# A change to a kernel

A Trainium2 kernel in Tile. Each change is traced through the code before it is run; then its result is given, and at the end why.

## The inputs

From the reference program:

~~~python
D_MODEL = 1024
BATCH = 1
SEQ = 512
DEPTH = 2
HEAD_DIM = 64
ROPE_THETA = 10000.0
NORM_EPS = 1e-6
QBLK = 128
A_HEADS = 8
A_KV_HEADS = 2
A_GROUP = A_HEADS // A_KV_HEADS
A_WIDTH = A_HEADS * HEAD_DIM
NSA_BRANCHES = 3
CMP_LEN = 32
CMP_STRIDE = 16
CMP_HIDDEN = 2 * HEAD_DIM
SEL_LEN = 64
SEL_TOPK = 16
A_WINDOW = 512
FORCED_SCORE = 1e4
B_HEADS = 8
B_KV_HEADS = 1
B_GROUP = B_HEADS // B_KV_HEADS
B_WIDTH = B_HEADS * HEAD_DIM
B_WINDOW = 128
C_WIDTH = 512
C_GROUP_CH = 16
C_GROUPS = C_WIDTH // C_GROUP_CH
C_STATE = 64
DT_MIN = 1e-3
DT_MAX = 1e-1
D_FF = 4 * D_MODEL
N_BRANCH = 3
IN_WIDTHS = (A_WIDTH, NSA_BRANCHES * 2 * A_KV_HEADS * HEAD_DIM, NSA_BRANCHES * A_HEADS, B_WIDTH, 2 * B_KV_HEADS * HEAD_DIM, C_WIDTH, N_BRANCH * D_MODEL)
IN_COLS = sum(IN_WIDTHS)
kernel_name = 'hybrid_nsa_swa_s5_block'
~~~

The reference program's inputs, by name, type and shape:

~~~text
x: float32 [1, 512, 1024]
positions: int32 [1, 512]
norm_mix: float32 [2, 1024]
w_in: float32 [2, 1024, 5528]
nsa_cmp_pos: float32 [2, 2, 32, 64]
nsa_cmp_w1: float32 [2, 2, 2048, 128]
nsa_cmp_w2: float32 [2, 2, 128, 64]
swa_sinks: float32 [2, 8]
s5_a_re: float32 [2, 32, 64]
s5_a_im: float32 [2, 32, 64]
s5_log_dt: float32 [2, 32]
s5_b_re: float32 [2, 32, 64, 16]
s5_b_im: float32 [2, 32, 64, 16]
s5_c_re: float32 [2, 32, 16, 64]
s5_c_im: float32 [2, 32, 16, 64]
s5_d: float32 [2, 512]
s5_glu_w: float32 [2, 512, 512]
s5_glu_b: float32 [2, 512]
w_branch_a: float32 [2, 512, 1024]
w_branch_b: float32 [2, 512, 1024]
w_branch_c: float32 [2, 512, 1024]
w_out: float32 [2, 1024, 1024]
norm_mlp: float32 [2, 1024]
w_mlp_up: float32 [2, 1024, 4096]
w_mlp_down: float32 [2, 4096, 1024]
norm_final: float32 [1024]
~~~

## The kernel

This version passes the check below. Parts that the changes do not touch are left out, as marked.

~~~python
import math
from contextlib import ExitStack, contextmanager
import numpy as np
import concourse.bass as bass
import concourse.tile as tile
from concourse import mybir
F32 = mybir.dt.float32
F32R = mybir.dt.float32r
AF = mybir.ActivationFunctionType
OP = mybir.AluOpType
AX = mybir.AxisListType
PSUM = bass.MemoryType.PSUM
DRAM = bass.MemoryType.DRAM
L, S, D = 2, 512, 1024
KT = D // 128
TT = S // 128
NEG = -1e38
STB = 0
PD = 9, 16, 7
NP = 8
EPS = 1e-6
C_MA = 0
C_MB = 512
C_MC = 768
C_IF = 896
C_E = 928
C_SG = 944
C_NSG = 945
C_HPI = 946
C_N = 948
def constants():
    c = np.zeros((128, C_N), np.float32)
    p = np.arange(128)
    later = p[None, :] > p[:, None]
    c[:, C_MA + 384:C_MA + 512] = np.where(later, NEG, 0.0)
    c[:, C_MB:C_MB + 128] = np.where(later, 0.0, NEG)
    c[:, C_MB + 128:C_MB + 256] = np.where(later, NEG, 0.0)
    n = np.arange(32)
    for t in range(TT):
        ok = (16 * n[None, :] + 31 <= 128 * t + p[:, None]) & (n[None, :] < 31)
        c[:, C_MC + 32 * t:C_MC + 32 * t + 32] = np.where(ok, 0.0, NEG)
    c[:, C_IF:C_IF + 32] = (10000.0 ** (-np.arange(32) / 32.0)).astype(np.float32)[None, :]
    for h in range(16):
        c[112 + h, C_E + h] = 1.0
    c[:64, C_SG], c[64:, C_SG] = 1.0, -1.0
    c[:64, C_NSG], c[64:, C_NSG] = -1.0, 1.0
    c[:, C_HPI] = math.pi / 2
    return c
def bcast_rows(ap1d, n):
    return bass.AP(tensor=ap1d.tensor, offset=ap1d.offset, ap=[[0, 128], [1, n]])
class Trunk:
    def __init__(self, ctx, tc, I, out, layers=L, dbg=None):
        self.ctx, self.tc, self.nc, self.I, self.out, self.layers = ctx, tc, tc.nc, I, out, layers
        self.dbg = dbg or {}
        self.bg, self.turned = [], {}
        ent = ctx.enter_context
        self.cp = ent(tc.tile_pool(name="cp", bufs=1))
        self.wp = ent(tc.tile_pool(name="wp", bufs=3))
        self.hp = ent(tc.tile_pool(name="hp", bufs=1))
        self.dr = ent(tc.tile_pool(name="dr", bufs=1, space=DRAM))
    def dump(self, name, ap):
        if name in self.dbg:
            self.nc.sync.dma_start(self.dbg[name], ap)
    @contextmanager
    def after(self, pins):
        with ExitStack() as s:
            for i in pins:
                s.enter_context(self.tc.issue_after(i.ins))
            yield
    def spawn(self, gen, delay=1):
        item = [delay, gen]
        self.bg.append(item)
        return item
    def advance(self, item):
        try:
            item[0] = next(item[1]) or 1
        except StopIteration:
            self.bg.remove(item)
    def tick(self):
        for item in list(self.bg):
            item[0] -= 1
            if item[0] <= 0:
                self.advance(item)
    def drain(self, *items):
        for item in items or list(self.bg):
            while item in self.bg:
                self.advance(item)
    @contextmanager
    def banks(self, **bufs):
        with self.tc.tile_pool(name="ps", bufs=1, reuse_waits="tile", space=PSUM) as p:
            self.ps, self.nb = p, bufs
            yield
    def bank(self, tag):
        return self.ps.tile([128, 512], F32, name="b_" + tag, tag=tag, bufs=self.nb[tag])
    def raw(self, src, a, b):
        raw = self.wp.tile([128, a, b], F32, name="wr", tag="wr", bufs=2)
        self.nc.sync.dma_start(raw, src)
        return raw
    def piece(self, src, a, b, eng=None):
        if eng == "add" or eng == "fill" and self.early:
            return self.split_add(src, self.raw(src, a, b))
        return self.split(self.raw(src, a, b), None if eng == "fill" else eng)
    def split_add(self, src, raw):
        nc = self.nc
        hi = self.wp.tile(raw.shape, F32R, name="wh", tag="wh", bufs=3)
        lo = self.wp.tile(raw.shape, F32R, name="wl", tag="wl", bufs=3)
        nc.scalar.activation(lo, raw, AF.Copy, scale=-1.0)
        nc.scalar.copy(hi, raw)
        nc.gpsimd.dma_start(lo, src, accum_op=OP.add)
        return hi, lo
    def split(self, raw, eng=None):
        nc = self.nc
        hi = self.wp.tile(raw.shape, F32R, name="wh", tag="wh", bufs=3)
        lo = self.wp.tile(raw.shape, F32R, name="wl", tag="wl", bufs=3)
        nc.scalar.copy(hi, raw)
        (eng or nc.vector).tensor_tensor(lo, raw, hi.bitcast(F32), op=OP.subtract)
        return hi, lo
# ... lines 118 to 123 left out
    def setup(self):
# ... lines 125 to 135 left out
        nc.vector.memset(self.hpi, math.pi / 2)
    def reduce_angle(self, pool, ang, n, name):
        nc = self.nc
        k = pool.tile([128, n], F32, name=name + "_k")
        nc.vector.tensor_scalar(k, ang, 1.0 / (2 * math.pi), 12582912.0, op0=OP.mult, op1=OP.add)
        nc.vector.tensor_scalar(k, k, -12582912.0, None, op0=OP.add)
        c1 = 6.28125
        r2 = 2 * math.pi - c1
# ... lines 144 to 153 left out
    def rope_tables(self):
# ... lines 155 to 158 left out
        with self.tc.tile_pool(name="rt", bufs=1) as p:
            pi = p.tile([128, TT], mybir.dt.int32, name="posi")
            nc.sync.dma_start(pi, I["pos"])
            pf = p.tile([128, TT], F32, name="posf")
            nc.vector.tensor_copy(pf, pi)
# ... lines 164 to 205 left out
    def new_h(self):
        self.h = [self.hp.tile([128, KT, S], F32R, name=n, tag=n, bufs=1) for n in ("hh", "hl")]
# ... lines 208 to 231 left out
    def y_pool(self):
        self.yp_cm = self.tc.tile_pool(name="yp", bufs=1, side="right", reuse_waits="tile")
        self.yp = self.yp_cm.__enter__()
    def last_turn(self, tag):
        self.pins = [self.norm_turn(TT - 1, c, self.xlast[c], tag) for c in range(2)][1]
    def norm_turn(self, t, c, xg, tag):
# ... lines 238 to 243 left out
        return nc.scalar.copy(oh, b3), nc.vector.tensor_tensor(ol, b3, oh.bitcast(F32), op=OP.subtract)
    def first_norm(self, pa):
# ... lines 246 to 250 left out
        for t in range(TT):
# ... lines 252 to 255 left out
            elif t < 3:
                raw.append(self.raw(I["wkv01"][0, t - 1], 2, 512))
# ... lines 258 to 264 left out
        def gained(t):
            with self.after(self.pins):
# ... lines 267 to 269 left out
                xg.append([self.norm_half(t, c, r) for c in range(2)])
        def lead(t):
            if t < 2:
                with self.after([self.pow_done]):
                    pre.append(self.split(raw[t], nc.gpsimd))
# ... lines 275 to 277 left out
            if t == STB:
                with self.after(self.pins):
                    init.append(next(steps))
# ... lines 281 to 286 left out
        self.pins = [self.xg_done]
        gained(1)
        init, steps = [], self.s5_init(0, pa)
        with self.after([self.xg_done, self.sq_done]):
            next(steps)
        return lead, pre, init
    def s5_init(self, l, p):
        nc, I = self.nc, self.I
        V = nc.vector
        Q = nc.gpsimd
        self.r8 = self.cp.tile([128, 32], F32, name="r8", tag="r8", bufs=2)
        def t32(name):
            return p.tile([128, 32], F32, name=name)
        aa = p.tile([128, 2, 32], F32, name="s5a")
        Q.dma_start(aa, I["s5a"][l])
        dt = t32("dt")
        Q.dma_start(dt, bcast_rows(I["s5_log_dt"][l], 32))
        nc.scalar.activation(dt, dt, AF.Exp)
        ar, ai = aa[:, 0], aa[:, 1]
        mag, th, cs, sn = t32("mag"), t32("th"), t32("cs"), t32("sn")
        V.tensor_tensor(mag, dt, ar, op=OP.mult)
        nc.scalar.activation(mag, mag, AF.Exp)
        V.tensor_tensor(th, dt, ai, op=OP.mult)
        self.reduce_angle(p, th, 32, "s5")
        G3 = p.tile([128, 3, 6, 32], F32, name="G3", tag="gx", bufs=1)
        GA, GC, GS = (G3[:, i] for i in range(3))
        for k in range(6):
            V.tensor_scalar(GA[:, k], th, 8.0 * 2 ** k, None, op0=OP.mult)
        flat = [x.rearrange("p k g -> p (k g)") for x in (GA, GC, GS)]
        self.reduce_angle(p, flat[0], 192, "g8")
        yield
        self.sincos(p, th, 32, cs, sn, "s5")
        self.sincos(p, flat[0], 192, flat[1], flat[2], "g8")
        PR = p.tile([128, 9, 32], F32, name="PR")
        PI = p.tile([128, 9, 32], F32, name="PI")
        T1, T2 = (p.tile([128, 4, 32], F32, name=n) for n in ("T1", "T2"))
        def cmul(orr, oi, xr, xi, yr, yi, t1, t2, eng=V):
            eng.tensor_tensor(t1, xr, yr, op=OP.mult)
            eng.tensor_tensor(t2, xi, yi, op=OP.mult)
            eng.tensor_tensor(orr, t1, t2, op=OP.subtract)
            eng.tensor_tensor(t1, xr, yi, op=OP.mult)
            eng.tensor_tensor(t2, xi, yr, op=OP.mult)
            eng.tensor_tensor(oi, t1, t2, op=OP.add)
        V.memset(PR[:, 8], 1.0)
        V.memset(PI[:, 8], 0.0)
        V.tensor_tensor(PR[:, 7], mag, cs, op=OP.mult)
        V.tensor_tensor(PI[:, 7], mag, sn, op=OP.mult)
        cmul(PR[:, 6], PI[:, 6], PR[:, 7], PI[:, 7], PR[:, 7], PI[:, 7], T1[:, 0], T2[:, 0])
        b2 = [128, 2, 32]
        cmul(PR[:, 4:6], PI[:, 4:6], PR[:, 6:8], PI[:, 6:8], PR[:, 6:7].to_broadcast(b2), PI[:, 6:7].to_broadcast(b2),
             T1[:, 0:2], T2[:, 0:2])
        b4 = [128, 4, 32]
        cmul(PR[:, 0:4], PI[:, 0:4], PR[:, 4:8], PI[:, 4:8], PR[:, 4:5].to_broadcast(b4), PI[:, 4:5].to_broadcast(b4),
             T1, T2)
        V.tensor_tensor(mag, mag, mag, op=OP.mult)
        V.tensor_tensor(mag, mag, mag, op=OP.mult)
        V.tensor_tensor(self.r8, mag, mag, op=OP.mult)
        co_r, co_i, nr, dn, t1, t2 = (t32(n) for n in ("co_r", "co_i", "nr", "dn", "t1", "t2"))
        V.tensor_tensor(t1, ar, ar, op=OP.mult)
        V.tensor_tensor(t2, ai, ai, op=OP.mult)
        V.tensor_tensor(dn, t1, t2, op=OP.add)
        V.reciprocal(dn, dn)
        V.tensor_scalar(nr, PR[:, 7], -1.0, None, op0=OP.add)
        ni = PI[:, 7]
        V.tensor_tensor(t1, nr, ar, op=OP.mult)
        V.tensor_tensor(t2, ni, ai, op=OP.mult)
        V.tensor_tensor(t1, t1, t2, op=OP.add)
        V.tensor_tensor(co_r, t1, dn, op=OP.mult)
        V.tensor_tensor(t1, ni, ar, op=OP.mult)
        V.tensor_tensor(t2, nr, ai, op=OP.mult)
        V.tensor_tensor(t1, t1, t2, op=OP.subtract)
        V.tensor_tensor(co_i, t1, dn, op=OP.mult)
        yield PR, PI, co_r, co_i, GC, GS, T1, T2, cmul
    def s5_prep(self, l, init=None):
# ... lines 361 to 374 stand in the diff
                V.tensor_copy(s_[:, 1], GS[:, 3 * hl])
                for k in (1, 2):
                    n = 1 << k
                    bs = [128, n, 32]
# ... lines 379 to 385 stand in the diff
                ed = p.tile([128, 8, 16], F32, name="ed", bufs=nl)
                LQ.dma_start(ed, bcast_rows(I["s5_d"][l, q * 128:(q + 1) * 128], 128).rearrange("p (g h) -> p g h", g=8))
                loaded.append((bc, ed))
            LQ = nc.sync
            ZI = p.tile([128, 8, 144], F32, name="ZI")
            nc.scalar.copy(ZI[:, :, 0:128], self.ident[:, None, :].to_broadcast([128, 8, 128]))
            load(0)
            pins.close()
            yield PD[1]
            for q in range(4):
                pins.enter_context(self.after(self.pins))
                gs = slice(8 * q, 8 * q + 8)
                kd = self.dr.tile([16, 15, 8, 16], F32, name=f"kd{l}{q}")
                win_d = self.dr.tile([128, 8, 128], F32, name=f"win{l}{q}")
# ... lines 400 to 405 stand in the diff
                V.tensor_scalar(Y2, Y2, self.nsg, None, op0=OP.mult)
                V.tensor_scalar(ZI[:, :, 128:144], Z1, self.sg, None, op0=OP.mult)
                sh = [128, 8, 16]
                cr_b = co_r[:, gs, None].to_broadcast(sh)
                ci_b = co_i[:, gs, None].to_broadcast(sh)
                XX = p.tile([128, 576], F32, name="XX", tag="gx", bufs=1)[:, 0:512].rearrange("p (a b g h) -> p a b g h", a=2, b=2, g=8)
                X, TX = XX[:, 0], XX[:, 1]
                V.tensor_tensor(X[:, 0], Y1, cr_b, op=OP.mult)
                V.tensor_tensor(TX[:, 0], Y2, ci_b, op=OP.mult)
                V.tensor_tensor(X[:, 1], Y2, cr_b, op=OP.mult)
                V.tensor_tensor(TX[:, 1], Y1, ci_b, op=OP.mult)
                V.tensor_tensor(X[:, 0], X[:, 0], TX[:, 0], op=OP.add)
# ... lines 418 to 450 stand in the diff
                    bk = self.bank("t")
                    for i in range(n):
                        nc.tensor.matmul(bk[:, i * 144:(i + 1) * 144], wp_[:, g0 + i].rearrange("p s h -> p (s h)"), ZI[:, g0 + i], start=True, stop=True)
                    b3 = bk[:, 0:144 * n].rearrange("p (g c) -> p g c", g=n)
                    gn = slice(g0, g0 + n)
                    nc.scalar.copy(wi[:, gn], b3[:, :, 0:128])
                    V.tensor_tensor(ed[:, gn], ed[:, gn], b3[:, :, 128:144], op=OP.add)
# ... lines 458 to 465 stand in the diff
        part = lambda a, kt, ts: a[kt][:, ts] if isinstance(a, list) else a[:, kt, ts]
        banks = [self.bank("mm") for _ in range(TT)]
        ws = {}
        order = [(kp, t) for kp in range(4) for t in range(TT)]
        if lead:
            order[0:2 * TT] = [(kp, t) for a in (0, 2) for kp in range(2) for t in (a, a + 1)]
        for kp, t in order:
            if lead and kp == 0:
                lead(t)
            if kp < len(pre):
                ws[kp] = pre[kp]
            if kp not in ws:
                with self.after(self.turned[0] if lead and kp < 2 else []):
                    ws[kp] = self.piece(src[kp], 2, n, None if lead else eng)
            w = ws[kp]
            ts = slice(t, S, TT) if stride else slice(t * 128, (t + 1) * 128)
            for a, b in ((hh, 0), (hl, 0), (hh, 1)):
                for k in range(2):
                    kt = 2 * kp + k
                    nc.tensor.matmul(banks[t][:, 0:n], part(a, kt, ts), w[b][:, k], start=kt == 0 and b == 0 and a is hh, stop=kt == KT - 1 and b == 1)
            self.tick()
        for t in range(TT):
            evac(t, banks[t])
    def resident(self, pool, src, n=4):
        nc = self.nc
        hi, lo = [], []
        for kp in range(n):
            raw = self.wp.tile([128, 2, 512], F32, name="wr", tag="wr", bufs=2)
            nc.sync.dma_start(raw, src[kp])
            for k in range(2):
                h = pool.tile([128, 512], F32R, name="ah", tag="ah", bufs=self.nres)
                o = pool.tile([128, 512], F32R, name="al", tag="al", bufs=self.nres)
                nc.scalar.copy(h, raw[:, k])
                nc.vector.tensor_tensor(o, raw[:, k], h.bitcast(F32), op=OP.subtract)
                hi.append(h)
                lo.append(o)
        return hi, lo
    def add_x(self, t, c, bank):
        o = self.x[t][:, c * 512:(c + 1) * 512]
        self.nc.vector.tensor_tensor(o, bank, o, op=OP.add)
    def rope(self, pool, ps, t, out, shape):
        nc = self.nc
        n = int(np.prod(shape))
        a = pool.tile([128, *shape, 2, 32], F32, name="ropa", tag="ropa", bufs=1)
        b = pool.tile([128, *shape, 2, 32], F32, name="ropb", tag="ropb", bufs=1)
        for i in range(shape[0]) if len(shape) > 1 else [None]:
            pi, ai, bi = (ps, a, b) if i is None else (ps[:, i], a[:, i], b[:, i])
            p4 = pi.rearrange("p h (two i) -> p h two i", two=2)
            bs = [128, shape[-1], 2, 32]
            nc.vector.tensor_tensor(ai, p4, self.rcos[:, t, None].to_broadcast(bs), op=OP.mult)
            nc.vector.tensor_tensor(bi, p4[:, :, ::-1, :], self.rsin[:, t, None].to_broadcast(bs), op=OP.mult)
        names = " ".join("abc"[:len(shape)])
        a2, b2 = (x.rearrange(f"p {names} two i -> p ({names}) (two i)") for x in (a, b))
        nc.vector.tensor_tensor(out, a2, b2, op=OP.add)
    def mixing(self, l, h):
        tc = self.tc
# ... lines 522 to 531 stand in the diff
                    if l == 0:
                        pa = pool("pa")
                        *start, init = self.first_norm(pa.__enter__())
                    else:
                        start = [lambda t: t == TT - 1 and self.last_turn("y")]
                    self.project_init(l, pj)
                    if l == 0:
                        self.spawn(self.s5_prep(0, init), PD[0])
                    self.project_kv01(l, h, pj, *start)
                    self.project_kv2(l, h, pj)
                    self.project_qb(l, h, pj)
                    self.project_qa(l, h, pj)
# ... lines 544 to 555 stand in the diff
                self.scan_branch(l, h, p, fill, ya, ga, merged)
            with self.banks(mm=8):
                return self.w_out(l)
    def scan_branch(self, l, h, p, fill, ya, ga, merged):
        self.s5_u(l, h, p)
        z = [p.tile([128, 4, S], F32R, name=n, tag=n) for n in ("zh", "zl")]
        scan = self.spawn(self.s5(l, z, p), 2)
        for _ in fill:
            self.tick()
        for _ in self.merge(l, 0, ya, merged, ga):
            self.tick()
        gc, yc = [], None
        for ct in range(KT):
            if scan not in self.bg and yc is None:
                yc = self.glu(l, z, p)
            for _ in self.gate_tile(l, 2, ct, h, gc):
                self.tick()
        self.drain()
        yc = yc or self.glu(l, z, p)
        self.dump(f"yc{l}", yc[0].bitcast(F32))
        self.m = [], []
        for _ in self.merge(l, 2, yc, merged, gc):
            pass
    def q_pools(self, right, pool):
        merged = right.enter_context(pool("mp")).tile([128, KT, S], F32, name="merged")
        self.qp = right.enter_context(pool("qp"))
        return merged
    def s5_u(self, l, h, p):
        u = []
        def evac_u(s, b):
            if s == 0:
                u.append(p.tile([128, 2048], F32, name="u").rearrange("p (g s h) -> p g s h", g=32, s=4))
            self.nc.scalar.copy(u[0][:, :, s, :], b.rearrange("p (g h) -> p g h", g=32))
        self.proj_tok(h, self.I["wu"][l], 512, evac_u, stride=True, eng="add" if l == 0 else None)
        self.u = u[0]
    def s5(self, l, z, p):
        q = [self.s5_quarter(l, i, z, p) for i in range(4)]
        next(q[0])
        yield 2
        next(q[0])
        yield 3
        for i in range(1, 4):
            next(q[i])
            yield 2
            next(q[i - 1])
            yield 3
            next(q[i - 1], None)
            next(q[i])
            yield 3
        yield 3
        next(q[3])
        yield 3
        next(q[3], None)
    def s5_quarter(self, l, q, z, p):
        nc = self.nc
        V = nc.vector
        zh, zl = z
        kd, win_d, m_d, cs_d = self.s5d[q]
        win = p.tile([128, 8, 128], F32, name="win", bufs=1)
        tp = p.tile([128, 8, 8, 16], F32, name="tp", bufs=1)
        cst = p.tile([128, 2, 8, 64], F32, name="cst", bufs=1)
        nc.gpsimd.dma_start(win, win_d)
        nc.gpsimd.dma_start(cst, cs_d)
        win_k = bass.AP(tensor=kd.tensor, offset=kd.offset, ap=[[128, 8], [1920, 16], [1, 1024]])
        nc.gpsimd.dma_start(tp.rearrange("p s g h -> p (s g h)"), win_k)
        cosT, sinS = cst[:, 0], cst[:, 1]
        U = p.tile([128, 8, 64], F32, name="U", bufs=2)
        b = self.bank("t")
        for i in range(4):
            nc.tensor.transpose(b[:, i * 128:(i + 1) * 128], self.u[:, 8 * q + 2 * i:8 * q + 2 * i + 2], self.ident)
        b5 = b.rearrange("p (i c two) -> p i c two", i=4, two=2)
        for par in range(2):
            for hb in range(2):
                f = nc.scalar.copy
                f(U[64 * hb:64 * hb + 64, par::2, :], b5[64 * par:64 * par + 64, :, :, hb])
        yield
        mt = p.tile([128, 8, 128], F32, name="mt", bufs=1)
        nc.gpsimd.dma_start(mt, m_d)
# ... lines 634 to 643 left out
        V.tensor_tensor(A, b13, cosT, op=OP.mult)
        V.tensor_tensor(B, B, sinS, op=OP.mult)
        V.tensor_tensor(A, A, B, op=OP.add)
        for g in range(8):
            r = self.r8[:, 8 * q + g:8 * q + g + 1].to_broadcast([128, 64])
# ... lines 649 to 667 left out
        self.z_done = V.tensor_tensor(zl[:, q], t1, zh[:, q].bitcast(F32), op=OP.subtract)
    def glu(self, l, z, p):
        nc, I = self.nc, self.I
        V = nc.vector
# ... lines 672 to 677 left out
        for cp_ in range(2):
            w = self.piece(I["wglu"][l, cp_], 8, 128)
            for ci in range(2):
                ct = 2 * cp_ + ci
                banks.append(self.bank("mm"))
                for kt in range(4):
                    self.mm3(banks[ct], (w[0][:, 4 * ci + kt], w[1][:, 4 * ci + kt]), (zh[:, kt], zl[:, kt]), kt == 0, kt == 3)
        for ct in range(4):
# ... lines 686 to 694 left out
            V.scalar_tensor_tensor(ol, src, 0.5, oh.bitcast(F32), op0=OP.mult, op1=OP.subtract)
        return zh, zl
    def fill(self, l, h, yb, merged, ga):
        for ct in range(KT):
# ... lines 699 to 701 left out
        yield from self.merge(l, 1, yb, merged, eng="fill")
        for ct in range(KT):
            while self.q_free <= ct:
                yield 0
            yield from self.gate_tile(l, 0, ct, h, ga, "fill")
    def gate(self, l, br, ct, h, eng):
        w = self.piece(self.I["wg"][l, br, ct], 8, 128, eng)
        b = self.bank("mm")
        for kt in range(KT):
            self.mm3(b, (w[0][:, kt], w[1][:, kt]), (h[0][:, kt], h[1][:, kt]), kt == 0, kt == KT - 1)
# ... lines 712 to 714 left out
    def gate_first(self, l, br, ct, h, merged, eng=None):
        b = yield from self.gate(l, br, ct, h, eng)
        self.nc.scalar.activation(merged[:, ct], b, AF.Tanh, scale=0.5)
    def gate_tile(self, l, br, ct, h, out, eng=None):
        t = self.qp.tile([128, S], F32, name=f"gt{ct}", tag="q", bufs=8)
        b = yield from self.gate(l, br, ct, h, eng)
        self.nc.scalar.activation(t, b, AF.Tanh, scale=0.5)
        out.append(t)
    def merge(self, l, br, y, merged, gates=None, eng=None):
        nc, I = self.nc, self.I
        for cp_ in range(4):
            w2 = self.piece(I["wp"][l, br, cp_], 8, 128, eng)
            for ci in range(2):
# ... lines 728 to 739 left out
                if br == 2:
# ... lines 741 to 745 left out
                    nc.vector.scalar_tensor_tensor(ml, merged[:, ct], 0.5, mh.bitcast(F32), op0=OP.mult, op1=OP.subtract)
                    self.m[0].append(mh)
                    self.m[1].append(ml)
    def attend_out(self, pool, bank, y, hts, t):
# ... lines 750 to 759 left out
        nc.vector.tensor_tensor(ol, y32, oh.bitcast(F32), op=OP.subtract)
    def q_stack(self, pool, q4):
        nc = self.nc
        qd = pool.tile([128, 4, 2, 64], F32, name="qd", tag="qd", bufs=2)
        nc.scalar.copy(qd, q4[:, :, None, :].to_broadcast([128, 4, 2, 64]))
        b = self.bank("q")
        for i in range(4):
            nc.tensor.transpose(b[:, i * 128:(i + 1) * 128], qd[:, i].rearrange("p two d -> p (two d)"), self.ident)
# ... lines 768 to 771 left out
        nc.vector.tensor_tensor(ql, b3, qh.bitcast(F32), op=OP.subtract)
        return qh, ql
    def v_split(self, out, ps):
        nc = self.nc
        nc.scalar.copy(out[:, :, 0:64], ps)
        nc.vector.tensor_tensor(out[:, :, 64:128], ps, out[:, :, 0:64].bitcast(F32), op=OP.subtract)
    def p_parts(self, pool, blocks, rows=None):
# ... lines 779 to 784 left out
        if rows is not None:
            nc.vector.tensor_tensor(ph[rows:128], b[rows:128], ph[rows:128].bitcast(F32), op=OP.subtract)
            return ph
        pl = pool.tile([128, 512], F32R, name="ptl", tag="ptl", bufs=2)
        nc.vector.tensor_tensor(pl, b, ph.bitcast(F32), op=OP.subtract)
# ... lines 790 to 816 left out
    def k_parts(self, k, b, t, n=2):
# ... lines 818 to 821 left out
        for h in range(n):
            self.nc.vector.tensor_tensor(o[h][r[1 - h]], b[r[h]], o[h][r[h]].bitcast(F32), op=OP.subtract)
    def project_kv2(self, l, h, p):
        nc = self.nc
        kds = []
        def evac(t, b):
# ... lines 828 to 836 left out
            kds.append(kd)
# ... lines 838 to 843 left out
        self.proj_tok(h, self.I["wkv2"][l], 408, evac, eng="add" if l == 0 else None)
        self.spawn(turn(), 6)
    def project_kv01(self, l, h, p, lead=None, pre=()):
# ... lines 847 to 855 left out
        def evac(t, b):
# ... lines 857 to 862 left out
            kds.append((kd, v0))
# ... lines 864 to 872 left out
        self.proj_tok(h, self.I["wkv01"][l], 512, evac, eng="add" if l == 0 else None, lead=lead, pre=pre)
        self.cmp = self.spawn(turn(), 2)
    def project_qb(self, l, h, p):
        self.proj_tok(h, self.I["wqb"][l], 512, self.evac_q(p, "qb"), eng="add" if l == 0 else None)
    def project_qa(self, l, h, p):
        self.proj_tok(h, self.I["wqa"][l], 512, self.evac_q(p, "qa"))
    def compress(self, l, p):
        nc, I, ck = self.nc, self.I, self.ck
        V = nc.vector
# ... lines 882 to 885 left out
        for j in range(2):
            bh = self.bank("y")
            w1s = []
            def load(w):
                w1 = p.tile([128, 2, 128], F32, name="cw1", tag="cw1", bufs=4)
                nc.sync.dma_start(w1, I["cw1"][l, j, w // 2][:, 2 * (w % 2):2 * (w % 2) + 2])
                w1s.append(w1)
# ... lines 893 to 913 left out
            if j == 0:
# ... lines 915 to 917 left out
                V.tensor_tensor(self.kcst[64:128], bo3[64:128], self.kcst[64:128].bitcast(F32), op=OP.subtract)
            else:
                hd = p.tile([128, 2, 4, 32], F32, name="chd", tag="chd", bufs=1)
                V.tensor_copy(hd, hid[:, :, None, :].to_broadcast([128, 2, 4, 32]))
# ... lines 922 to 926 left out
                for r in (32, 96):
                    o = self.vcst[r:r + 32, :, 0:64]
                    V.tensor_tensor(o, bo3[r:r + 32], o.bitcast(F32), op=OP.subtract)
    def b_parts(self, l, p, yb, t, hg):
        nc = self.nc
        V = nc.vector
        nk = 1 if t == 0 else 2
        P = []
        def scores():
# ... lines 936 to 940 left out
            for i2 in range(2):
                b = self.bank("s")
                Pt = p.tile([128, 2, 256], F32, name="bP", tag="P", bufs=NP)
                P.append(Pt)
# ... lines 945 to 955 left out
            V.tensor_tensor(es, sk, mx, op=OP.subtract)
# ... lines 957 to 967 left out
        def product():
            by = self.bank("y")
            todo = []
            for kb in range(nk):
                ph, pl = self.p_parts(p, [P[i // 2][:, i % 2, kb * 128:kb * 128 + 128] for i in range(4)])
                todo.append((self.vb[:, t + 1 - nk + kb], ph, pl))
                yield 0.6, 0.43
                yield from self.av(by, todo, kb == nk - 1)
            self.attend_out(p, by, yb, 2 * hg, t)
# ... lines 977 to 991 left out
    def a_parts(self, l, p, ya, t, kvh, br):
        nc = self.nc
        V = nc.vector
# ... lines 995 to 1007 left out
        def compressed_scores():
# ... lines 1009 to 1014 left out
            V.scalar_tensor_tensor(u["Pc"], bc[:, 0:128].rearrange("p (h n) -> p h n", h=4), 0.125, mc[:, None].to_broadcast(sh), op0=OP.mult, op1=OP.add)
            yield 0.2, 0.86
        def compressed():
# ... lines 1018 to 1021 left out
            V.tensor_tensor(Pc, Pc, nm[:, 0, :, None].to_broadcast(sh), op=OP.add)
# ... lines 1023 to 1027 left out
            V.tensor_tensor(Pc, Pc, den[:, 0, :, None].to_broadcast(sh), op=OP.mult)
            Pd = p.tile([128, 4, 4, 32], F32, name="aPd", tag="aPd", bufs=1)
            nc.scalar.copy(Pd, Pc[:, :, None, :].to_broadcast([128, 4, 4, 32]))
            u["Pd"] = Pd
        def scores():
            if br == 1:
                u["q"] = self.q_stack(p, self.qa[t][:, 4 * kvh:4 * kvh + 4])
                yield 0.6, 0.43
                m = p.tile([128, 3, 3, 4], F32, name="am", tag="am", bufs=2)
                u["mx"], u["nm"], u["den"] = (m[:, i] for i in range(3))
                u["g"] = self.gates[:, t].rearrange("p (b k i) -> p b k i", b=3, k=2)[:, :, kvh]
                u["Pc"] = p.tile([128, 4, 32], F32, name="aPc", tag="aPc", bufs=2)
                if not joint:
                    yield from compressed_scores()
                    yield from compressed()
            q, g, mx, nm, den = (u[k] for k in ("q", "g", "mx", "nm", "den"))
            for i in range(4):
                b = self.bank("s")
                kk = self.k[br][:, kvh, 0:128 * nk]
                if joint:
                    kk = self.kc1[:, kvh, 0:32 + 128 * nk]
                o = b[:, 0:kk.shape[1]]
                nc.tensor.matmul(o, q[0][:, i], kk, start=True, stop=False)
                nc.tensor.matmul(o, q[1][:, i], kk, start=False, stop=True)
                if joint:
                    V.scalar_tensor_tensor(u["Pc"][:, i], o[:, 0:32], 0.125, mc, op0=OP.mult, op1=OP.add)
                    o = o[:, 32:]
                Pt = p.tile([128, S], F32, name="aP", tag="P", bufs=NP)
                P.append(Pt)
                V.tensor_tensor_reduce(Pt[:, 0:128 * nk], o, self.maskA[:, 512 - 128 * nk:512], scale=0.125, scalar=-1e30,
                                       op0=OP.add, op1=OP.max, accum_out=mx[:, br, i:i + 1])
                yield 0.1 + 0.13 * nk, 0.107 * max(2, nk)
            if joint:
                yield from compressed()
            neg_max(br)
            for i in range(4):
                w = P[i][:, 0:128 * nk]
                nc.scalar.activation(w, w, AF.Exp, bias=nm[:, br, i:i + 1], accum_out=den[:, br, i:i + 1])
            yield 0.1, 0
            inverse(br)
            for i in range(4):
                w = P[i][:, 0:128 * nk]
                V.tensor_scalar(w, w, den[:, br, i:i + 1], g[:, br, i:i + 1], op0=OP.mult, op1=OP.mult)
            yield 0.5 + 0.3 * nk, 0
        def product():
            todo = []
            if br == 1:
                u["by"] = self.bank("y")
                pc = self.p_parts(p, [u["Pd"][:, i].rearrange("p r n -> p (r n)") for i in range(4)], rows=64)
                todo.append((self.vcst[:, kvh], pc, None))
                yield 0.6, 0.43
            else:
                todo = u["todo"]
            u["todo"] = todo
            for kb in range(nk):
                ph, pl = self.p_parts(p, [P[i][:, kb * 128:kb * 128 + 128] for i in range(4)])
                todo.append((self.v[br][:, kvh, kb], ph, pl))
                yield 0.6, 0.43
                yield from self.av(u["by"], todo, br == 2 and kb == nk - 1)
            if br == 2:
                self.attend_out(p, u["by"], ya, 2 * kvh, t)
                yield 1.0, 0
        return scores, product
    def attention(self, l, p, yb, yp, fill):
        nc = self.nc
        self.sk = p.tile([128, 8], F32, name="sk")
        nc.sync.dma_start(self.sk, bcast_rows(self.I["swa_sinks"][l], 8))
        ya = [None, None]
        self.started = False
        debt = 0.0
        def step(gen):
            nonlocal debt
            r = next(gen, None)
            if r is None:
                return False
            debt += 1.15 * r[0] - r[1]
            while debt > 2.0:
                g = next(fill, None)
                if not g:
                    debt = 0.0
                    break
                debt -= g
            return True
        def units():
            for t in range(TT):
                for hg in range(2):
                    yield False, *self.b_parts(l, p, yb, t, hg)
            for t in range(TT):
                for kvh in range(2):
                    for br in (1, 2):
                        if ya[0] is None:
                            ya[:] = [yp.tile([128, 4, S], F32R, name=n, tag=tg) for n, tg in (("yah", "yh"), ("yal", "yl"))]
                        sc, pr = self.a_parts(l, p, ya, t, kvh, br)
                        yield True, sc(), pr()
        prev, self.b_done, was_a = iter(()), False, False
        self.q_free = 0
        left = TT * 6
        self.early = True
        for is_a, sc, pr in units():
            self.b_done = was_a
            if is_a:
                self.q_free = 4 + (4 * TT + 1 - left) // 4
            left -= 1
            self.early = left > 2
            a = b = True
            while a or b:
                a = a and step(sc)
                b = b and step(prev)
            prev, was_a = pr, is_a
        while step(prev):
            pass
        self.q_free = KT
        return ya
    def w_out(self, l):
        nc, I = self.nc, self.I
        self.xp = self.tc.tile_pool(name="xp", bufs=1, reuse_waits="tile")
        xp = self.xp.__enter__()
        self.x = [xp.tile([128, D], F32, name=f"x{t}") for t in range(TT)]
        for t in range(TT):
            src = I["x"][t * 128:(t + 1) * 128] if l == 0 else self.xd[t]
            nc.sync.dma_start(self.x[t], src)
        with self.tc.tile_pool(name="mhl", bufs=1, reuse_waits="tile") as p:
            self.norm_begin(p, I["norm_mlp"][l])
            mh, ml = self.m
            def evac(t, b):
                self.add_x(t, 0, b)
                self.norm_sum(t, 0)
            self.proj_tok(self.m, I["wo"][l, 0], 512, evac)
            self.nres = 8
            wh, wl = self.resident(p, I["wo"][l, 1])
            h = self.new_h()
            for t in range(TT):
                b = self.bank("mm")
                ts = slice(t * 128, (t + 1) * 128)
                def mm(o, a, z):
                    for kt in range(KT):
                        self.mm3(o, (mh[kt][:, ts], ml[kt][:, ts]), (wh[kt][:, a:z], wl[kt][:, a:z]), kt == 0, kt == KT - 1)
                mm(b, 0, 512)
                if t:
                    self.norm_T(t - 1)
                self.add_x(t, 1, b)
                self.norm_sum(t, 1)
            self.norm_last(xp.tile([128, 2, 512], F32, name="xgl"))
        self.dump(f"xm{l}", self.x[0])
        return h
    def mlp(self, l, h):
        nc, I, tc = self.nc, self.I, self.tc
        last = l == self.layers - 1
        low = None if last else "add"
        with tc.tile_pool(name="mlp", bufs=1, reuse_waits="tile") as p, self.banks(mm=7, t=1):
            prep = iter(()) if last else self.s5_prep(l + 1)
            steps = ((0, 2), (0, 5), (1, 1), (1, 3), (1, 6), (2, 1), (2, 3), (2, 6), (3, 1), (3, 3))
            later = []
            for fc in range(4):
                act = []
                for f in range(8):
                    if (fc, f) in steps:
                        next(prep, None)
                    if not later:
                        two = (f, f + 1) if (fc, f) == (0, 0) else (f,)
                        parts = [(self.piece(I["wup"][l, fc * 8 + g], 8, 128, low), self.bank("mm")) for g in two]
                        for a, z in ((0, S - 128), (S - 128, S)) if len(two) > 1 else ((0, S),):
                            for w, b in parts:
                                for kt in range(KT):
                                    if z < S and b is parts[1][1] and kt == 3:
                                        self.last_turn("t")
                                    self.mm3(b[:, a:z], (w[0][:, kt], w[1][:, kt]), (h[0][:, kt, a:z], h[1][:, kt, a:z]), kt == 0, kt == KT - 1)
                        later = [b for w, b in parts]
                    b = later.pop(0)
                    r = p.tile([128, S], F32, name="rel", tag="rel", bufs=3)
                    ah = p.tile([128, S], F32R, name="ah", tag="ah", bufs=16)
                    al = p.tile([128, S], F32R, name="al", tag="al", bufs=16)
                    nc.scalar.activation(r, b, AF.Relu)
                    nc.vector.tensor_tensor(r, b, r, op=OP.mult)
                    self.pins = (nc.scalar.copy(ah, r), nc.vector.tensor_tensor(al, r, ah.bitcast(F32), op=OP.subtract))
                    act.append((ah, al))
                for cc in range(2):
                    if fc == 3 and cc == 1:
                        break
                    banks = [self.bank("mm") for _ in range(TT)]
                    for kp in range(4):
                        w = self.piece(I["wdn"][l, fc, cc, kp], 2, 512, low)
                        for t in range(TT):
                            for k in range(2):
                                f = 2 * kp + k
                                ts = slice(t * 128, (t + 1) * 128)
                                self.mm3(banks[t], (act[f][0][:, ts], act[f][1][:, ts]), (w[0][:, k], w[1][:, k]), f == 0, f == 7)
                    if fc == 3:
                        nrm = self.tc.tile_pool(name="nrm", bufs=1, reuse_waits="tile")
# ... lines 1217 to 1248 left out
            if not last:
                self.y_pool()
                self.norm_last(self.yp.tile([128, 4, S], F32, name="xgl", tag="yh"))
# ... lines 1252 to 1261 left out
def layout(inp):
    f = np.ascontiguousarray
    g = {k: np.asarray(v) for k, v in inp.items()}
    w = g["w_in"].reshape(L, KT, 128, -1)
# ... lines 1266 to 1274 left out
    o["wg"] = f(w[..., 2456:].reshape(L, KT, 128, 3, 8, 128).transpose(0, 3, 4, 2, 1, 5))
# ... lines 1276 to 1279 left out
    o["wup"] = f(g["w_mlp_up"].reshape(L, KT, 128, 32, 128).transpose(0, 3, 2, 1, 4))
# ... lines 1281 to 1308 left out
~~~

## The check

Each version is built for the chip and then run in the instruction-level simulator with its race detector on. The run must end, and the outputs must be finite and agree with the reference within bounds. A version can fail by a data race, a semaphore race, a deadlock, NaN or inf, wrong values, a read of memory that it has not written, or a refusal by the build. The simulator fills memory that was never written with NaN and refuses most reads of bytes that still belong to an earlier tile. Tile gives a tile its slot at its first write; tiles of one tag take their slots in the order in which the code first writes them, while other ready work may be reordered; a deadlock over slots is found when the kernel is built.

## Change 1, to the kernel above

~~~diff
--- before.py
+++ after.py
@@ -361,14 +361,15 @@
         nc, I, tc = self.nc, self.I, self.tc
         self.s5d = []
         nb = 2 if l else 1
+        acc = l == 0
         V = nc.vector
         pins = ExitStack()
         with tc.tile_pool(name="prep", bufs=1, side="right", reuse_waits="tile") as p:
             pins.enter_context(self.after(self.pins))
             PR, PI, co_r, co_i, GC, GS, T1, T2, cmul = init[0] if init else list(self.s5_init(l, p))[1]
-            PH = p.tile([128, 2, 2, 8, 32], F32, name="PH")
+            PH = p.tile([128, 2, 2, 32, 8], F32, name="PH")
             for hl in range(2):
-                c_, s_ = PH[:, 0, hl], PH[:, 1, hl]
+                c_, s_ = (PH[:, x, hl].rearrange("p g a -> p a g") for x in range(2))
                 V.memset(c_[:, 0], 1.0)
                 V.memset(s_[:, 0], 0.0)
                 V.tensor_copy(c_[:, 1], GC[:, 3 * hl])
@@ -379,7 +380,13 @@
                     gc, gsn = (x[:, 3 * hl + k:3 * hl + k + 1].to_broadcast(bs) for x in (GC, GS))
                     cmul(c_[:, n:2 * n], s_[:, n:2 * n], c_[:, 0:n], s_[:, 0:n], gc, gsn, T1[:, 0:n], T2[:, 0:n])
             V.tensor_scalar(PH[:, 1], PH[:, 1], self.sg, None, op0=OP.mult)
+            if acc:
+                PN = p.tile([128, 32, 8], F32, name="PN")
+                V.tensor_scalar(PN, PH[:, 1, 1], -1.0, None, op0=OP.mult)
+                NI = p.tile([128, 9, 32], F32, name="NI")
+                V.tensor_scalar(NI, PI, -1.0, None, op0=OP.mult)
             loaded, nl = [], 2
+            put = lambda: None
             def load(q):
                 bc = p.tile([128, 4, 8, 16], F32, name="bc", bufs=nl)
                 LQ.dma_start(bc, I["s5bc"][l, q])
@@ -400,6 +407,7 @@
                 m_d = self.dr.tile([128, 8, 128], F32, name=f"md{l}{q}")
                 cs_d = self.dr.tile([128, 2, 8, 64], F32, name=f"cs{l}{q}")
                 self.s5d.append((kd, win_d, m_d, cs_d))
+                put()
                 nc.gpsimd.dma_start(kd[:, 8:15].rearrange("h a g b -> h a (g b)"), self.c[0:16, None, C_MA:C_MA + 128].to_broadcast([16, 7, 128]))
                 bc, ed = loaded.pop(0)
                 Y1, Y2, Z1, Z2 = (bc[:, i] for i in range(4))
@@ -418,33 +426,47 @@
                 V.tensor_tensor(X[:, 1], X[:, 1], TX[:, 1], op=OP.subtract)
                 s4 = [128, 8, 8, 16]
                 def powers(u, e0, name, sign=OP.add):
-                    o = p.tile([128, 8, 8, 16], F32, name=name, tag="pw", bufs=2)
-                    tm = p.tile([128, 8, 8, 16], F32, name=name + "t", tag="pw", bufs=2)
-                    pr, pi = (x[:, e0:e0 + 8, gs].rearrange("p e g -> p g e")[:, :, :, None].to_broadcast(s4) for x in (PR, PI))
+                    o = p.tile([128, 8, 8, 16], F32, name=name, tag="pw", bufs=4 if acc else 2)
+                    tm = p.tile([128, 8, 8, 16], F32, name=name + "t", tag="pw", bufs=4 if acc else 2)
+                    im = NI if acc and sign == OP.subtract else PI
+                    pr, pi = (x[:, e0:e0 + 8, gs].rearrange("p e g -> p g e")[:, :, :, None].to_broadcast(s4) for x in (PR, im))
                     u1, u2 = (x[:, :, None, :].to_broadcast(s4) for x in u)
                     V.tensor_tensor(o, u1, pr, op=OP.mult)
                     V.tensor_tensor(tm, u2, pi, op=OP.mult)
-                    V.tensor_tensor(o, o, tm, op=sign)
+                    if acc:
+                        nc.gpsimd.dma_start(o, tm, accum_op=OP.add)
+                    else:
+                        V.tensor_tensor(o, o, tm, op=sign)
                     return o
                 wp_ = powers((X[:, 0], X[:, 1]), 1, "wpn")
                 E = p.tile([128, 2, 8, 8, 8], F32, name="E", tag="E", bufs=nb)
-                Et = p.tile([128, 8, 8, 8], F32, name="Et", bufs=nb)
+                Et = p.tile([128, 2, 8, 8, 8] if acc else [128, 8, 8, 8], F32, name="Et", bufs=nb)
                 eng = V
                 se = [128, 8, 8, 8]
-                hr, hi = (PH[:, x, 1, :, gs].rearrange("p a g -> p g a")[:, :, :, None].to_broadcast(se) for x in range(2))
-                lr, li = (PH[:, x, 0, :, gs].rearrange("p b g -> p g b")[:, :, None, :].to_broadcast(se) for x in range(2))
+                hr, hi = (PH[:, x, 1, gs][:, :, :, None].to_broadcast(se) for x in range(2))
+                lr, li = (PH[:, x, 0, gs][:, :, None, :].to_broadcast(se) for x in range(2))
                 eng.tensor_tensor(E[:, 0], hr, lr, op=OP.mult)
-                eng.tensor_tensor(Et, hi, li, op=OP.mult)
-                eng.tensor_tensor(E[:, 0], E[:, 0], Et, op=OP.subtract)
                 eng.tensor_tensor(E[:, 1], hr, li, op=OP.mult)
-                eng.tensor_tensor(Et, hi, lr, op=OP.mult)
-                eng.tensor_tensor(E[:, 1], E[:, 1], Et, op=OP.add)
-                nc.gpsimd.dma_start(cs_d, E.rearrange("p two g a b -> p two g (a b)"))
+                if acc:
+                    eng.tensor_tensor(Et[:, 0], PN[:, gs][:, :, :, None].to_broadcast(se), li, op=OP.mult)
+                    eng.tensor_tensor(Et[:, 1], hi, lr, op=OP.mult)
+                    nc.gpsimd.dma_start(E, Et, accum_op=OP.add)
+                else:
+                    eng.tensor_tensor(Et, hi, li, op=OP.mult)
+                    eng.tensor_tensor(E[:, 0], E[:, 0], Et, op=OP.subtract)
+                    eng.tensor_tensor(Et, hi, lr, op=OP.mult)
+                    eng.tensor_tensor(E[:, 1], E[:, 1], Et, op=OP.add)
+                def put():
+                    nc.gpsimd.dma_start(cs_d, E.rearrange("p two g a b -> p two g (a b)"))
+                if not acc:
+                    put()
                 V.tensor_tensor(ed, ed, self.c[:, None, C_E:C_E + 16].to_broadcast(sh), op=OP.mult)
                 pins.close()
                 if q < 3:
                     load(q + 1)
                 yield PD[2]
+                if acc:
+                    put()
                 wi = p.tile([128, 8, 128], F32, name="wi", bufs=1)
                 for g0 in (0, 3, 6):
                     n = min(3, 8 - g0)
@@ -458,8 +480,15 @@
                 nc.sync.dma_start(bass.AP(tensor=kd.tensor, offset=kd.offset, ap=[[128, 8], [1920, 16], [1, 128]]), ed.rearrange("p g h -> p (g h)"))
                 nc.scalar.dma_start(win_d, wi)
                 mo = powers((ZI[:, :, 128:144], Z2), 0, "mo", OP.subtract)
-                nc.gpsimd.dma_start(m_d, mo.rearrange("p g s h -> p g (s h)"))
+                def put():
+                    nc.gpsimd.dma_start(m_d, mo.rearrange("p g s h -> p g (s h)"))
+                if not acc:
+                    put()
+                    put = lambda: None
                 yield 1
+            if acc:
+                yield PD[2]
+                put()
     def proj_tok(self, h, src, n, evac, stride=False, eng=None, lead=None, pre=()):
         nc = self.nc
         hh, hl = h
@@ -522,10 +551,8 @@
         with ExitStack() as right:
             def pool(name, side="right"):
                 return tc.tile_pool(name=name, bufs=1, side=side, reuse_waits="tile")
-            if l == 0:
-                self.y_pool()
-            right.push(self.yp_cm)
-            yp = self.yp
+            if l:
+                right.push(self.yp_cm)
             with pool("qkv", "left") as self.qkv:
                 with pool("pj", "left") as pj, self.banks(mm=4, s=1, t=1, y=2):
                     merged = self.q_pools(right, pool)
@@ -544,12 +571,14 @@
                     self.drain()
                     if l == 0:
                         pa.__exit__(None, None, None)
+                        self.y_pool()
+                        right.push(self.yp_cm)
                 self.ybp = right.enter_context(pool("ybp"))
                 yb = [self.ybp.tile([128, 4, S], F32R, name=n, tag=n) for n in ("ybh", "ybl")]
                 with pool("att", "left") as p, self.banks(mm=2, s=2, t=2, q=1, y=1):
                     ga = []
                     fill = self.fill(l, h, yb, merged, ga)
-                    ya = self.attention(l, p, yb, yp, fill)
+                    ya = self.attention(l, p, yb, self.yp, fill)
                     self.dump(f"yb{l}", yb[0].bitcast(F32))
                     self.dump(f"ya{l}", ya[0].bitcast(F32))
             with pool("post", "left") as p, self.banks(mm=4, s=1, t=1, y=2):
~~~

### Trace

1. The hunks in order, without judgement.
   - Hunk 1: `acc = l == 0`. `PH` goes from [128,2,2,8,32] to [128,2,2,32,8], and `c_`, `s_` become rearranged views of it.
   - Hunk 2: for `acc`, new tiles `PN` [128,32,8] and `NI` [128,9,32] in pool `prep`, and `put = lambda: None`.
   - Hunk 3: `put()` after `self.s5d.append(...)`, at the top of each quarter.
   - Hunk 4: tag `pw` gets 4 buffers for `acc`, and the combine becomes an accumulating DMA. `Et` becomes [128,2,8,8,8], and `E` is combined by one accumulating DMA. The store to `cs_d` moves into a `put` called after `yield PD[2]`.
   - Hunk 5: the store to `m_d` moves into a second `put`. For `acc` it is called later, by hunk 3 or after the loop behind a `yield PD[2]`.
   - Hunks 6 and 7: in layer 0 the pool `yp` is opened after `pa` exits. `attention` gets `self.yp`.

2. `PH` layout. `PH[:, x, hl].rearrange("p g a -> p a g")` gives [128,8,32], so `c_[:, 0]` is [128,32] with a step of 8 elements. Writes at a=0, a=1, then 2:4 and 4:8 cover all 8 values of a. `T1[:, 0:n]` for n=4 is [128,4,32], which matches. Reads `PH[:, x, 1, gs]` give [128,8,8] as (p,g,a), the same order as the removed rearrange produced. `PH[:, 1]` is scaled by `self.sg` after it is filled. This closes on the matching shapes.

3. Signs. `PN` is -1 times `PH[:, 1, 1]` after the `sg` scaling, so it equals -hi. `Et[:, 0]` = -hi·li and `Et[:, 1]` = hi·lr. Adding them to `E[:, 0]` = hr·lr and `E[:, 1]` = hr·li gives the same two results as before. In `powers`, `NI` = -PI replaces the subtraction for `mo`, and `wp_` uses `PI` with an add. `NI` covers all 9 exponents and is written before the loop. The values agree.

4. Are the accumulating DMAs legal and ordered? `nc.gpsimd.dma_start(o, tm, accum_op=OP.add)` is issued from GpSimd, F32 to F32, with no cast and both sides in SBUF. The Trainium skill's DMA page allows accumulate on the software path only, and warns that another access to the same bytes while the accumulate is open loses data. Each destination here is a tile with tracked accesses: V writes `o`, the DMA updates it, then the matmul or the `put` reads it. Each element is named once. The semaphores for that chain are generated from tile accesses, so nothing is left unordered.

5. Slots of `pw`. Per quarter the first writes are wpn, wpnt, mo, mot: four tiles on four slots. The last readers of wpn(0) are the matmuls of quarter 0, and the last reader of mo(0) is the `put()` at the top of quarter 1, issued before mo(1) is written. For `E` with `nb` = 1, E(1) needs the store of E(0), which is issued after `yield PD[2]` in quarter 0. No cycle.

6. Space. Additions in layer 0: `pw` 2 × 4096 = 8192, `PN` 1024, `NI` 1152, `Et` 2048 bytes, together 12416 per partition. The late `yp` takes away its tags yh and yl, 8192 each (4 × 512 × 4), from the same period: 16384. The growth is covered. A full total cannot be formed from the printed lines.

7. Right-side pool order in layer 0. It is now mp, qp, pa, prep. `self.drain()` runs `s5_prep` to its end, so prep closes. Then `pa.__exit__` runs, then yp and ybp open. On exit the stack undoes ybp, yp, qp, mp. That is last-in first-out. In layer 1, `self.yp_cm` was opened in `mlp` and is pushed first. Does anything use `self.yp` earlier in layer 0? The body of `first_norm` is partly left out. Its printed lines and `s5_init` use `pa` and no `yp`, and the printed tiles `yah`, `yal` are made in `attention`. No fault appears in printed lines.

8. Which variables does the deferred `put` see? For `cs_d`: `def put(): nc.gpsimd.dma_start(cs_d, E...)` is called after `yield PD[2]` in the same trip of the loop. `cs_d` and `E` have not been rebound, so quarter q stores E(q) into cs{l}{q}. This one closes.

9. For `m_d`: the body is `nc.gpsimd.dma_start(m_d, mo.rearrange(...))`. Both names are locals of `s5_prep` held by closure, so they are looked up at the call. Trips for l = 0:
   - q=0: `m_d` = md00. The top `put()` is the empty lambda. At the end `mo` = mo0 and `put` is defined but not called.
   - q=1: `m_d = self.dr.tile(..., name=f"md{l}{q}")` runs first and rebinds `m_d` to md01. Then `self.s5d.append(...)`, then `put()`. The store goes from mo0 to md01.
   - q=2: `m_d` = md02 before `put()`, so mo1 goes to md02.
   - q=3: mo2 goes to md03.
   - After the loop: `put()` stores mo3 to md03.
   So md00 gets no write at all, md01 holds mo0, md02 holds mo1, and md03 ends with mo3.

10. Could another statement fill md00? The only printed writer of any `m_d` is this `put`. For l=0 the immediate call is guarded by `if not acc`, which is false. The tuple in `self.s5d[0]` holds md00 itself, bound at append time, so the later rebinding does not redirect the reader.

11. The reader. `scan_branch` spawns `self.s5(l, z, p)`, and `s5` first steps `q[0]` twice. In `s5_quarter(0, 0, ...)`, `kd, win_d, m_d, cs_d = self.s5d[q]` gives md00. After the first yield, `nc.gpsimd.dma_start(mt, m_d)` reads all 128 × 8 × 128 elements of it. The consumers of `mt` lie in left-out lines, but the DMA itself already reads DRAM that no instruction has written. Each schedule meets this, because the missing writer does not depend on timing.

12. Layer 1: `if not acc: put()` is called right after the definition, with the current `m_d`, then `put` is reset to the empty lambda. It is correct there. In layer 0, md01 and md02 would also carry the matrices of the preceding quarter. That would be a wrong-values fault, but its first read comes after that of md00.

13. Weighing. Layout, signs, slots, pool order and the accumulating DMAs close. The late-bound `m_d` is certain: quarter 0's DRAM tile is read with no write. The read comes before any use of the shifted matrices, so the forecast is a read of never-written memory. The smaller alternatives are that it shows as NaN, or that the build rejects a tile with no first write.

Verdict before the run: it reads memory that it has not written, or goes out of bounds (chance of passing: 3 in 100).

### Result

The version produced NaN or inf.

~~~text
NonfiniteError: md00_762 has 131072 nan elements, 100%
~~~

## Trying a fix

Steps 9 to 11 found this fault. The message names `md00`, and its 131072 elements are 128 × 8 × 128, the whole unwritten tile. The repair binds `m_d` and `mo` when `put` is defined; the `cs_d` closure runs before its names change.

~~~diff
--- before.py
+++ after.py
@@ -481,5 +481,5 @@
                 nc.scalar.dma_start(win_d, wi)
                 mo = powers((ZI[:, :, 128:144], Z2), 0, "mo", OP.subtract)
-                def put():
+                def put(m_d=m_d, mo=mo):
                     nc.gpsimd.dma_start(m_d, mo.rearrange("p g s h -> p g (s h)"))
                 if not acc:
~~~

Each deferred store now takes its own quarter's destination: `mo` of quarters 0 to 3 goes to `md00` to `md03`, once each. The number, place and source of the DMAs stay the same, so slots and space do not grow. The failing version already built. The remaining risk is a race or wrong value behind the NaN, in the accumulating DMAs or left-out readers; the signs and shapes close, so a pass is likely. Chance of passing: 90 in 100.

The patched version passed the check.

The run confirms that the patch cures the fault: every quarter's `mo` reaches its own tile, and the outputs agree with the reference; the patched version was not run on a chip. Nothing of the change is given up, since the store stays deferred, and no order is added. Binding `mo` was not needed, because it is rebound only after the call. No other printed place needs mending. The accumulating DMAs and the pool move were not tested alone.

## Why change 1 failed

The deciding rule is Python's, and the code shows it at work: a closure looks up an outer local when it is called, while a default argument is fixed at the definition. Before the change the store was issued in its own trip, ahead of any rebinding. A chip would be harmed too (not run): quarter 0 would load whatever its DRAM held, and quarters 1 and 2 the preceding quarter's matrices.

The trace in hindsight. The forecast was right about the cause, a load of quarter 0's tile that no store fills, but not about how it is reported. Step 9 decided it by tracing the rebinding of `m_d`, and steps 10 and 11 joined it to the reader. The false part is step 13, "the forecast is a read of never-written memory", with NaN among "the smaller alternatives": the check stopped on NaN. Step 12's shifted matrices in the tiles of quarters 1 and 2 are real by the code, and the patched version does not have them. Its passing run leaves no failure from space, slots or pool order, which steps 5 to 7 examined, step 6 without a full total and step 7 partly over left-out lines of `first_norm`.

To carry over. When an immediate store becomes a closure called later, list each outer name it uses and check whether any is rebound before the call. Then check that each DRAM tile that is read still has its own writer.
